# A change to a kernel

A Trainium2 kernel in raw Bass. Each change is traced through the code before it is run; then its result is given, and at the end why.

## The inputs

From the reference program:

~~~python
D_MODEL = 1024
BATCH = 1
SEQ = 1024
DEPTH = 1
N_MEM = 256
GDN_HEADS = 4
GDN_HEAD_DIM = 128
GDN_CONV = 4
GDN_CHUNK = 64
SWA_HEADS = 8
SWA_HEAD_DIM = 64
DILATED_BRANCHES = ((128, 1), (512, 4), (2048, 16))
SWA_BLOCK = 128
MEM_HEADS = 4
MEM_HEAD_DIM = D_MODEL // MEM_HEADS
D_FF = 2816
EPS = 1e-6
GDN_W = GDN_HEADS * GDN_HEAD_DIM
SWA_W = SWA_HEADS * SWA_HEAD_DIM
MIX_W = GDN_W + SWA_W
IN_SIZES = (GDN_W, GDN_W, GDN_W, GDN_W, GDN_HEADS, GDN_HEADS, SWA_W, SWA_W, SWA_W)
IN_COLS = sum(IN_SIZES)
IN_SPLITS = tuple(int(c) for c in np.cumsum(IN_SIZES)[:-1])
kernel_name = "hybrid_gdn_dilated_alibi_macaron_sandwich"
_drawn_inputs = setup_inputs
def setup_inputs(seed: int = 0) -> dict:
    key = jax.random.key(seed)
    ks = iter(jax.random.split(key, 40))
    nrm = lambda shape, fan_in: jax.random.normal(next(ks), shape, jnp.float32) * (fan_in ** -0.5)
    gain = lambda n: 1.0 + 0.05 * jax.random.normal(next(ks), (DEPTH, n), jnp.float32)
    x = jax.random.normal(next(ks), (BATCH, SEQ, D_MODEL), jnp.float32)
    mem = jax.random.normal(next(ks), (BATCH, N_MEM, D_MODEL), jnp.float32)
    a_log = jnp.log(jax.random.uniform(next(ks), (DEPTH, GDN_HEADS), jnp.float32, 1.0, 16.0))
    dt = jnp.exp(jax.random.uniform(next(ks), (DEPTH, GDN_HEADS), jnp.float32,
                                    np.log(1e-3), np.log(1e-1)))
    dt_bias = dt + jnp.log(-jnp.expm1(-dt))
    return {
        "x": x,
        "mem": mem,
        "ffn1_pre_g": gain(D_MODEL),
        "ffn1_w_gate": nrm((DEPTH, D_MODEL, D_FF), D_MODEL),
        "ffn1_w_up": nrm((DEPTH, D_MODEL, D_FF), D_MODEL),
        "ffn1_w_down": nrm((DEPTH, D_FF, D_MODEL), D_FF),
        "ffn1_post_g": gain(D_MODEL),
        "mix_pre_g": gain(D_MODEL),
        "w_in": nrm((DEPTH, D_MODEL, IN_COLS), D_MODEL),
        "gdn_conv_w": nrm((DEPTH, GDN_CONV, 3 * GDN_W), GDN_CONV),
        "gdn_a_log": a_log,
        "gdn_dt_bias": dt_bias,
        "gdn_norm_g": gain(GDN_HEAD_DIM),
        "w_out": nrm((DEPTH, MIX_W, D_MODEL), MIX_W),
        "mix_post_g": gain(D_MODEL),
        "mem_pre_g": gain(D_MODEL),
        "mem_kv_g": gain(D_MODEL),
        "mem_wq": nrm((DEPTH, D_MODEL, D_MODEL), D_MODEL),
        "mem_wk": nrm((DEPTH, D_MODEL, D_MODEL), D_MODEL),
        "mem_wv": nrm((DEPTH, D_MODEL, D_MODEL), D_MODEL),
        "mem_wo": nrm((DEPTH, D_MODEL, D_MODEL), D_MODEL),
        "mem_post_g": gain(D_MODEL),
        "ffn2_pre_g": gain(D_MODEL),
        "ffn2_w_gate": nrm((DEPTH, D_MODEL, D_FF), D_MODEL),
        "ffn2_w_up": nrm((DEPTH, D_MODEL, D_FF), D_MODEL),
        "ffn2_w_down": nrm((DEPTH, D_FF, D_MODEL), D_FF),
        "ffn2_post_g": gain(D_MODEL),
    }
def setup_inputs(seed=0):
    import zlib
    import numpy as np
    out = dict(_drawn_inputs(seed))
    spreads = {}
    factors = {'ffn2_pre_g': 2.937, 'ffn2_post_g': 4.208}
    for name, (base, spread) in spreads.items():
        noise = np.random.default_rng([zlib.crc32(name.encode()), seed]).standard_normal(out[name].shape)
        drawn = base * np.exp(spread * noise) if base else spread * noise
        out[name] = __import__('jax').numpy.asarray(drawn.astype(out[name].dtype))
    for name, factor in factors.items():
        out[name] = (out[name] * factor).astype(out[name].dtype)
    return out
~~~

## The kernel

This version passes the check below. Parts that the changes do not touch are left out, as marked.

~~~python
from contextlib import ExitStack
import math
import concourse.bass as bass
from concourse import mybir
F32 = mybir.dt.float32
F32R = mybir.dt.float32r
I32 = mybir.dt.int32
ACT = mybir.ActivationFunctionType
ALU = mybir.AluOpType
AXX = mybir.AxisListType.X
P = 128
D = 1024
S = 1024
NMEM = 256
DFF = 2816
KT = D // P
TOK = 512
HALVES = S // TOK
TT = TOK // P
FT = DFF // P
CHUNKS = (8, 7, 7)
assert sum(CHUNKS) == FT
EPS = 1e-6
GH, GD = 4, 128
AH, AD = 8, 64
GW = GH * GD
AB0 = 4 * GW
QB0 = AB0 + 2 * GH
LEVELS = (2, 4, 8, 16, 32, 64)
MH, MD = 4, 256
NEG = -1.0e30
FFN_STEPS = sum(CHUNKS) + len(CHUNKS) * (KT // 2)
GDN_STEPS = 2 * GW * 4 // (2 * P) // 2
ATT_STEPS = 3 * AH * AD // (2 * P)
MIX_STEPS = GDN_STEPS + 1 + ATT_STEPS + KT // 2
KV_STEPS = KT
MEM_STEPS = KT
FFN1_0 = 0
MIX_0 = FFN1_0 + HALVES * FFN_STEPS
KV_0 = MIX_0 + HALVES * MIX_STEPS
MEM_0 = KV_0 + KV_STEPS
FFN2_0 = MEM_0 + HALVES * MEM_STEPS
STEPS = FFN2_0 + HALVES * FFN_STEPS
PRE_TILES = (4, 4, 4, 4, 2, 4, 4, 4, 4)
PRE_BASE = [sum(PRE_TILES[:i]) for i in range(len(PRE_TILES))]
POSTS_BEFORE = (0, 0, 1, 2, 3, 4, 4, 5, 6)
N_SMALL = 12
N_IDENT = 4
N_CONST = 8 + 3 * (1 + len(LEVELS))
PT_N = (0, AH * TT)
def hybrid_layer(nc, t):
    ctx = ExitStack()
    with ctx:
        def sb(name, shape, dt=F32, scope=ctx):
            return scope.enter_context(nc.sbuf_tensor(name, shape, dt))
        def sem(name):
            return ctx.enter_context(nc.semaphore(name))
        x = sb("x", [P, S // P, D])
        w_raw = sb("w_raw", [P, 2, 2, KT, P])
        w_hi = sb("w_hi", [P, 2, 2, KT, P], F32R)
        w_lo = sb("w_lo", [P, 2, 2, KT, P], F32R)
        h_hi = sb("h_hi", [P, KT, TOK], F32R)
        h_lo = sb("h_lo", [P, KT, TOK], F32R)
        arena = sb("arena", [P, 16, 512])
        xn = arena[:, 0:8, :].rearrange("p (t c) n -> p t (c n)", t=TT)
        oT = arena[:, 8:16, :]
        ident = sb("ident", [P, P])
        ones = sb("ones", [P, P])
        tri_u = sb("tri_u", [P, P])
        tri_s = sb("tri_s", [P, P])
        m_lvl = sb("m_lvl", [P, 1 + len(LEVELS), P])
        g_pre = sb("g_pre", [P, 5, KT])
        conv_w = sb("conv_w", [P, 12, 4])
        carry = sb("carry", [P, 12, 3])
        ngain = sb("ngain", [P, 1])
        dt_row = sb("dt_row", [P, GH])
        neg_a = sb("neg_a", [P, GH])
        state = sb("state", [P, GH, GD])
        yconv = arena[:, 6:8, :]
        ssq_pre = sb("ssq_pre", [P, 34])
        rs_pre = sb("rs_pre", [P, 34])
        ssq_post = sb("ssq_post", [P, 32])
        rs_post = sb("rs_post", [P, 32])
        half_pow = sb("half_pow", [P, 8])
        sm = sb("sm", [P, 24, 16])
        def scoped(specs):
            with ExitStack() as s:
                return [sb(n, sh, dt, s) for n, sh, dt in specs]
        act_hi, act_lo, sg, prod = scoped([
            ("act_hi", [P, 8, TOK], F32R), ("act_lo", [P, 8, TOK], F32R),
            ("sg", [P, 2, TOK], F32), ("prod", [P, 2, TOK], F32)])
        cT, zT, kb0, vn0 = scoped([
            ("cT", [P, 12, TOK], F32), ("zT", [P, GH, TOK], F32),
            ("kb0", [P, 4, TOK], F32), ("vn0", [P, TT, TOK], F32)])
        qmT, kmT, vm, memx = scoped([
            ("qmT", [P, KT, TOK], F32), ("kmT", [P, KT, NMEM], F32),
            ("vm", [P, 2, D], F32), ("memx", [P, 2, D], F32)])
        kb1, vn1, qbT = cT[:, 0:4, :], cT[:, 4:8, :], cT[:, 8:12, :]
        kb = (kb0, kb1)
        vn = (vn0, vn1)
        def post_bufs(r):
            places = {1: (vn0[:, 0:2, :], vn0[:, 2:4, :], kb0[:, 0:2, :]),
                      2: (cT[:, 10:12, :], zT[:, 0:2, :], zT[:, 2:4, :]),
                      3: (vn0[:, 0:2, :], vn0[:, 2:4, :], arena[:, 4:6, :])}
            got = places.get(r, (arena[:, 6:8, :], arena[:, 2:4, :], arena[:, 0:2, :]))
            return [v.rearrange("p a n -> p (a n)") for v in got]
        onat = zT
        def rawc(par):
            return arena[:, 0:8, :].rearrange("p a n -> p (a n)")[:, par * 2 * (TOK + 3):(par + 1) * 2 * (TOK + 3)].rearrange(
                "p (b n) -> p b n", b=2)
        def ptm(hd):
            return arena[:, 4 + 2 * (hd % 2):6 + 2 * (hd % 2), :]
        accp = [[ctx.enter_context(nc.psum_tensor(f"acc{a}{b}", [P, 512], F32)) for b in range(2)]
                for a in range(2)]
        side = ctx.enter_context(nc.psum_tensor("side", [P, 4, 512], F32))
        pre_junk = side[:, 2:4, :].rearrange("p a n -> p (a n)")
        def front_bank(b):
            return accp[b // 2][b % 2]
        def chunk_of(l, b):
            return cT[:, b * GH:(b + 1) * GH, l * P:(l + 1) * P]
        QN, KN, DECAY, T_, U_, AU = 0, 1, 4, 9, 10, 11
        A_S = (12, 13)
        R_, VNEW = 14, 15
        def a_of(n):
            return (5, 7)[n % 2]
        def qk_of(n):
            return (6, 8)[n % 2]
        def kd_of(n):
            return (3, 2)[n % 2]
        def bank(n):
            if n % 2:
                return [side[:, 0, :], side[:, 1, :]], side[:, 2, :], side[:, 3, :]
            return [accp[0][0][:], accp[0][1][:]], accp[1][0][:], accp[1][1][:]
        LAST = ([FFN1_0 + (h + 1) * FFN_STEPS - 1 for h in range(HALVES)]
                + [MIX_0 + (h + 1) * MIX_STEPS - 1 for h in range(HALVES)]
                + [MEM_0 + (h + 1) * MEM_STEPS - 1 for h in range(HALVES)]
                + [FFN2_0 + (h + 1) * FFN_STEPS - 1 for h in range(HALVES)])
        PRE_GAIN = (0, 0, 1, 1, 4, 2, 2, 3, 3)
        const_in = sem("const_in")
        x_in = [sem("x_in0"), sem("x_in1")]
        mem_in = sem("mem_in")
        grow_in = sem("grow_in")
        mask_st = sem("mask_st")
        neg_rdy = sem("neg_rdy")
        w_landed = [sem("w_landed0"), sem("w_landed1")]
        w_hi_ok = sem("w_hi_ok")
        w_lo_ok = sem("w_lo_ok")
        w_used = sem("w_used")
        act_evac = sem("act_evac")
        acc_free = sem("acc_free")
        act_hi_ok = sem("act_hi_ok")
        act_lo_ok = sem("act_lo_ok")
        dve_seq = sem("dve_seq")
        pre_ssq = sem("pre_ssq")
        pre_v = sem("pre_v")
        pre_rs = sem("pre_rs")
        pre_xn = sem("pre_xn")
        pre_tr = sem("pre_tr")
        pre_hi = sem("pre_hi")
        pre_lo = sem("pre_lo")
        post_tr = sem("post_tr")
        post_ssq = sem("post_ssq")
        post_v = sem("post_v")
        post_rs = sem("post_rs")
        post_x = sem("post_x")
        conv_ok = sem("conv_ok")
        conv_silu = sem("conv_silu")
        delta = {n: sem("d_" + n) for n in (
            "ab_psum",
            "ab_sbuf",
            "ab_exp",
            "g_ready",
            "g_sums",
            "g_spread",
            "g_exp",
            "beta_decay",
            "tok_major",
            "squares",
            "sumsq",
            "meansq",
            "roots",
            "qk_normed",
            "beta_v",
            "decay_exp",
            "decay",
            "decay_masked",
            "kqT_psum",
            "kqT_sbuf",
            "kk_qk",
            "A_ready",
            "qk_masked",
# ... lines 192 to 209 left out
            "out_squares",
            "out_sumsq",
            "out_meansq",
            "out_roots",
            "out_normed",
            "outT_psum",
            "gated",
            "mix_hi",
            "mix_lo",
        )}
        attn = {n: sem("a_" + n) for n in (
            "v_psum",
            "v_sbuf",
            "distance",
            "log_count",
            "bias",
            "scores",
            "max",
            "neg_max",
            "probs",
            "pT_psum",
            "pT_sbuf",
            "out_psum",
            "out_sbuf",
            "outT_psum",
            "out_hi",
            "out_lo",
        )}
        memo = {n: sem("m_" + n) for n in (
            "v_psum",
            "v_sbuf",
            "scores",
            "neg_max",
            "probs",
            "probs_normed",
            "pT_psum",
            "pT_sbuf",
            "out_psum",
            "out_hi",
            "out_lo",
        )}
        out_ok = sem("out_ok")
        def wcols(w, c0, nk=KT, r0=0):
            return w[0][r0:r0 + nk * P, c0].rearrange("(k p) n -> p k n", p=P)
        def pairs_of(buf, s, second):
            return buf.rearrange("p (g t) -> p g t", t=2 * s)[:, :, s * second:s * second + s]
        def bc_h(v):
            return v.unsqueeze(2).to_broadcast([P, GH, P])
        def bc_m(m):
            return m.unsqueeze(1).to_broadcast([P, GH, P])
        def steps(eng, first, n, body):
            pairs = n // 2
            peeled = pairs if pairs < 2 else int(first == 0)
            for k in range(2 * peeled):
                body(first + k, k, (first + k) % 2)
            if peeled < pairs:
                with eng.Fori(peeled, pairs) as i:
                    body(i * 2 + first, i * 2, first % 2)
                    body(i * 2 + (first + 1), i * 2 + 1, (first + 1) % 2)
            if n % 2:
                body(first + n - 1, n - 1, (first + n - 1) % 2)
        SK = (len(CHUNKS) - 1) * (KT // 2)
        def ffn_skip(base_skip, h, c):
            return base_skip + h * SK + max(0, c - 1) * (KT // 2)
        FFN1_SKIP, MID_SKIP = 0, HALVES * SK
        FFN2_SKIP = MID_SKIP
        FSTEP = [sum(CHUNKS[:c]) + c * (KT // 2) for c in range(len(CHUNKS))]
        block = ctx.enter_context(nc.Block())
        @block.sync
        def _(sp):
            def load(p, par, blocks):
                if not isinstance(p, int) or p >= 2:
                    sp.wait_ge(w_lo_ok, p - 1)
                for dst, src in blocks:
                    sp.dma_start(dst, src).then_inc(w_landed[par], 16)
            def pair(par, nk, a, b):
                return [(w_raw[:, par, 0, 0:nk, :], a), (w_raw[:, par, 1, 0:nk, :], b)]
            def cols(j, k, base=0):
                if isinstance(j, int):
                    return slice(base + (2 * j + k) * P, base + (2 * j + k + 1) * P)
                return bass.ds(j * (2 * P) + (base + k * P), P)
            def ffn(p0, wg, wu, wd, before=None):
                f0 = 0
                for c, nf in enumerate(CHUNKS):
                    def up(p, j, par, f0=f0):
                        cs = slice((f0 + j) * P, (f0 + j + 1) * P) if isinstance(j, int) else bass.ds(j * P + f0 * P, P)
                        load(p, par, pair(par, KT, wcols(wg, cs), wcols(wu, cs)))
                    def down(p, j, par, f0=f0, nf=nf):
                        load(p, par, pair(par, nf, wcols(wd, cols(j, 0), nf, f0 * P),
                                          wcols(wd, cols(j, 1), nf, f0 * P)))
                    if p0 == 0 and c == 0:
                        for k in range(TT):
                            sp.dma_start(x[:, k, :], t["x"][0][k * P:(k + 1) * P, :]).then_inc(x_in[0], 16)
                        up(0, 0, 0)
                        up(1, 1, 1)
                        for k in range(TT, S // P):
                            sp.dma_start(x[:, k, :], t["x"][0][k * P:(k + 1) * P, :]).then_inc(x_in[1], 16)
                        steps(sp, 2, nf - 2, lambda p, j, par: up(p, j + 2, par))
                    else:
                        steps(sp, p0 + FSTEP[c], nf, up)
                    steps(sp, p0 + FSTEP[c] + nf, KT // 2, down)
                    f0 += nf
            def plain(p0, n, w, base=0):
                steps(sp, p0, n, lambda p, j, par: load(p, par, pair(
                    par, KT, wcols(w, cols(j, 0, base)), wcols(w, cols(j, 1, base)))))
            for h in range(HALVES):
                ffn(FFN1_0 + h * FFN_STEPS, t["ffn1_w_gate"], t["ffn1_w_up"], t["ffn1_w_down"])
            for h in range(HALVES):
                p0 = MIX_0 + h * MIX_STEPS
                plain(p0, GDN_STEPS, t["w_in"])
                p = p0 + GDN_STEPS
                ab = wcols(t["w_in"], slice(AB0, AB0 + 2 * GH))
# ... lines 322 to 339 left out
            def keep(ins):
                n_mask[0] += 1
                ins.then_inc(mask_st, 1)
                pool.wait_ge(mask_st, n_mask[0])
# ... lines 344 to 366 left out
            def roots(ssq, rs, n0, n, own, own_n, done, scale=1.0 / D, eps=EPS):
                pool.tensor_scalar(rs[:, n0:n0 + n], ssq[:, n0:n0 + n], scale, eps, ALU.mult, ALU.add).then_inc(own, 1)
                pool.wait_ge(own, own_n)
                pool.tensor_tensor(rs[:, n0:n0 + n], rs[:, n0:n0 + n], half_pow[:, 0:n], ALU.pow).then_inc(done, 1)
            def pre(q):
                pool.wait_ge(pre_ssq, PRE_BASE[q] + PRE_TILES[q])
                roots(ssq_pre, rs_pre, PRE_BASE[q], PRE_TILES[q], pre_v, q + 1, pre_rs)
# ... lines 374 to 407 left out
                def output_roots(l):
                    n = h * TT + l
                    pool.wait_ge(delta["out_sumsq"], n + 1)
                    pool.tensor_scalar(sm[:, 14, 0:4], sm[:, 14, 4:8], 1.0 / GD, EPS, ALU.mult, ALU.add).then_inc(delta["out_meansq"], 1)
                    pool.wait_ge(delta["out_meansq"], n + 1)
                    pool.tensor_tensor(sm[:, 14, 8:12], sm[:, 14, 0:4], half_pow[:, 0:4], ALU.pow).then_inc(delta["out_roots"], 1)
# ... lines 414 to 417 left out
                    def block_of_a(v):
                        pool.tensor_tensor(arena[:, A_S[v % 2], :].rearrange("p (h c) -> p h c", h=GH),
                                           arena[:, a_of(n), :].rearrange("p (h c) -> p h c", h=GH),
                                           bc_m(m_lvl[:, v + 1, :]), ALU.mult).then_inc(delta["A_block"], 1)
# ... lines 422 to 478 left out
        def _(pe):
            def mm3(out, hi, lo, xh, xl, nk):
                for k in range(nk):
                    pe.matmul(out, hi[:, k, :], xh[:, k, :], start=(k == 0), stop=False)
                    pe.matmul(out, hi[:, k, :], xl[:, k, :], start=False, stop=False)
                    last = pe.matmul(out, lo[:, k, :], xh[:, k, :], start=False, stop=(k == nk - 1))
                return last
            def step(p, par, xh, xl, nk, n=TOK, blocks=2):
                pe.wait_ge(w_lo_ok, p + 1)
                if not isinstance(p, int) or p >= 2:
                    pe.wait_ge(acc_free, p - 1)
                for b in range(blocks):
                    last = mm3(accp[par][b][:, 0:n], w_hi[:, par, b], w_lo[:, par, b], xh, xl, nk)
                last.then_inc(w_used, 1)
# ... lines 493 to 502 left out
            def pre(q):
                for k in range(KT):
                    pre_k(q, k)
            def operand(q):
                pe.wait_ge(pre_lo, (q + 1) * KT)
            def post_tile(r, k):
                if k == 0:
                    pe.wait_ge(acc_free, LAST[r] + 1)
                elif k >= 2:
                    pe.wait_ge(post_x, r * TT + k - 1)
                for d in range(KT):
                    last = pe.transpose(side[:, 2 * (k % 2) + d // 4, (d % 4) * P:(d % 4 + 1) * P],
                                        oT[:, d, k * P:(k + 1) * P], ident[:])
                last.then_inc(post_tr, 1)
# ... lines 517 to 529 left out
            def h_step(p, j, par):
                step(p, par, h_hi, h_lo, KT)
            def ffn(p0, u0, r_prev, q_next):
                for c, nf in enumerate(CHUNKS):
                    first = p0 + FSTEP[c]
                    if c == 0 and r_prev is not None:
                        for k in range(TT):
                            h_step(first + k, k, (first + k) % 2)
                            post_tile(r_prev, k)
                        steps(pe, first + TT, nf - TT, h_step)
                    else:
                        steps(pe, first, nf, h_step)
                    u0 += nf
                    first += nf
                    if c == len(CHUNKS) - 1 and q_next is not None:
                        for j in range(KT // 2):
                            pre_k(q_next, 2 * j)
                            pre_k(q_next, 2 * j + 1)
                            if j:
                                step(first + j, (first + j) % 2, act_hi, act_lo, nf)
                            else:
                                first_down(first, nf, u0)
                    else:
                        first_down(first, nf, u0)
                        steps(pe, first + 1, KT // 2 - 1, lambda p, j, par: step(p, par, act_hi, act_lo, nf))
                return u0
            def heads(buf):
                return buf.rearrange("p (h c) -> p h c", h=GH)
# ... lines 558 to 566 left out
                def to_tokens(l, b):
                    for hd in range(GH):
                        last = pe.transpose(front_bank(b)[:, hd * P:(hd + 1) * P], chunk_of(l, b)[:, hd, :], ident[:])
                    last.then_inc(delta["tok_major"], 1)
                def to_channels(n, b, src):
                    for hd in range(GH):
                        last = pe.transpose(front_bank(b)[:, hd * P:(hd + 1) * P], arena[:, src, hd * P:(hd + 1) * P], ident[:])
                    last.then_inc(delta["kqT_psum"], 1)
# ... lines 575 to 605 left out
                def output_tr(l):
                    n = h * TT + l
                    pe.wait_ge(delta["out_normed"], n + 1)
                    for hd in range(GH):
                        last = pe.transpose(side[:, 3, hd * P:(hd + 1) * P], chunk_of(l, 2)[:, hd, :], ident[:])
                    last.then_inc(delta["outT_psum"], 1)
# ... lines 612 to 692 left out
                def key_tiles(u, g):
                    return range(g * TT, min(h * TT + u % TT + 1, (g + 1) * TT))
                def p_transposed(u, g):
                    n = h * len(units) + u
                    pbuf = arena[:, 4 + 2 * (n % 2):6 + 2 * (n % 2), :].rearrange("p a (c q) -> p (a c) q", q=P)
                    for c in key_tiles(u, g):
                        last = pe.transpose(bank(n)[1][:, (c % TT) * P:(c % TT + 1) * P], pbuf[:, c, :], ident[:])
                    last.then_inc(attn["pT_psum"], 1)
# ... lines 701 to 805 left out
            def kv_step(p, j, par):
                step(p, par, h_hi[:, :, 0:NMEM], h_lo[:, :, 0:NMEM], KT, NMEM)
# ... lines 808 to 840 left out
        def _(act):
            def prep(p, par):
                if isinstance(p, int) and p >= STEPS:
                    return
                act.wait_ge(w_landed[par], (p // 2 + 1) * 32 if isinstance(p, int) else p * 16 + (32 - 16 * par))
                if not isinstance(p, int) or p >= 2:
                    act.wait_ge(w_used, p - 1)
                act.activation(w_hi[:, par].rearrange("p b k n -> p (b k n)"),
                               w_raw[:, par].rearrange("p b k n -> p (b k n)"), ACT.Copy).then_inc(w_hi_ok, 1)
            def copy2(out, in_, s):
                act.activation(out, in_, ACT.Copy).then_inc(s, 1)
            def pre_a(q):
                n0, nt = PRE_BASE[q], PRE_TILES[q]
                if q == 4:
                    act.wait_ge(mem_in, 16)
                if q < 2:
                    act.wait_ge(x_in[q], 16 * TT)
                if POSTS_BEFORE[q]:
                    act.wait_ge(post_x, POSTS_BEFORE[q] * TT)
                for k in range(nt):
                    src = memx[:, k, :] if q == 4 else x[:, (TT * (q % 2) if q < 4 else TT * ((q + 1) % 2)) + k, :]
                    if n0 + k:
                        act.wait_ge(pre_ssq, n0 + k)
                    act.activation(pre_junk, src, ACT.Square, accum_out=ssq_pre[:, n0 + k:n0 + k + 1]).then_inc(pre_ssq, 1)
            def pre_k(q, k):
                w = PRE_TILES[q] * P
                act.wait_ge(pre_tr, q * KT + k + 1)
                act.activation(h_hi[:, k, 0:w], side[:, k % 4, 0:w], ACT.Copy,
                               scale=g_pre[:, PRE_GAIN[q], k:k + 1]).then_inc(pre_hi, 1)
            def pre_b(q):
                for k in range(KT):
                    pre_k(q, k)
            def post_tile(r, k):
                n = r * TT + k
                act.wait_ge(post_tr, n + 1)
                if n:
                    act.wait_ge(post_ssq, n)
                act.activation(post_bufs(r)[2], side[:, 2 * (k % 2):2 * (k % 2) + 2, :].rearrange("p a n -> p (a n)"),
                               ACT.Square, accum_out=ssq_post[:, n:n + 1]).then_inc(post_ssq, 1)
            def ffn(p0, r_prev, q_next):
                for c, nf in enumerate(CHUNKS):
                    def up(p, j, par, prep_at=1):
                        if prep_at == 1:
                            prep(p + 1, 1 - par)
                        act.wait_ge(w_used, p + 1)
                        act.activation(sg[:, par, :], accp[par][0][:], ACT.Silu).then_inc(act_evac, 1)
                        act.wait_ge(acc_free, p + 1)
                        dst = act_hi[:, j, :] if isinstance(j, int) else act_hi[:, bass.ds(j, 1), :].rearrange("p a n -> p (a n)")
                        act.activation(dst, prod[:, par, :], ACT.Copy).then_inc(act_hi_ok, 1)
                        if prep_at == 2:
                            prep(p + 2, par)
                    def down(p, j, par):
                        prep(p + 1, 1 - par)
                        if c == 0:
                            act.wait_ge(w_used, p + 1)
                            dst = oT[:, 2 * j, :] if isinstance(j, int) else oT[:, bass.ds(j * 2, 1), :].rearrange("p a n -> p (a n)")
                            act.activation(dst, accp[par][0][:], ACT.Copy).then_inc(act_evac, 1)
                    first = p0 + FSTEP[c]
                    if c == 0 and r_prev is not None:
                        prep(first + 1, 1 - first % 2)
                        for k in range(TT):
                            up(first + k, k, (first + k) % 2, 2 if k < TT - 1 else 0)
                            post_tile(r_prev, k)
                        steps(act, first + TT, nf - TT, lambda p, j, par: up(p, j + TT, par))
                    else:
                        if c == len(CHUNKS) - 1 and q_next is not None:
                            pre_a(q_next)
                        steps(act, first, nf, up)
                    first += nf
                    if c == len(CHUNKS) - 1:
                        for k in range(KT // 2):
                            if q_next is not None:
                                pre_k(q_next, 2 * k)
                                pre_k(q_next, 2 * k + 1)
                            down(first + k, k, (first + k) % 2)
                    else:
                        steps(act, first, KT // 2, down)
            def plain(p0, n, dst, cols=TOK, r_prev=None, q_next=None, ahead=False, two=False):
                def body(p, j, par, prep_at=1):
                    if prep_at == 1:
                        prep(p + 1, 1 - par)
                    act.wait_ge(w_used, p + 1)
                    d = dst[:, 2 * j, 0:cols] if isinstance(j, int) else dst[:, bass.ds(j * 2, 1), 0:cols].rearrange("p a n -> p (a n)")
                    act.activation(d, accp[par][0][:, 0:cols], ACT.Copy).then_inc(act_evac, 1)
                    if prep_at == 2:
                        prep(p + 2, par)
                if two:
                    if not ahead:
                        prep(p0 + 1, 1 - p0 % 2)
                    for k in range(n):
                        body(p0 + k, k, (p0 + k) % 2, 2)
                        if r_prev is not None:
                            post_tile(r_prev, k)
                        elif k == 0:
                            pre_a(q_next)
                elif q_next is None and not ahead:
                    steps(act, p0, n, body)
                else:
                    for k in range(n):
                        if q_next is not None and k == n // 2:
                            pre_a(q_next)
                        body(p0 + k, k, (p0 + k) % 2, 0 if ahead and k == 0 else 1)
            def mix_in(h):
                p0 = MIX_0 + h * MIX_STEPS
                prep(p0 + 1, 1 - p0 % 2)
                for j in range(6):
                    p, n = p0 + j, h * 6 + j
                    par = p % 2
                    act.wait_ge(w_used, p + 1)
                    raw = rawc(par)
                    act.activation(raw[:, 0, 3:3 + TOK], accp[par][0][:], ACT.Copy)
                    act.activation(raw[:, 1, 3:3 + TOK], accp[par][1][:], ACT.Copy).then_inc(act_evac, 1)
                    prep(p + 2, par)
                    act.wait_ge(conv_ok, n + 1)
                    act.activation(cT[:, 2 * j:2 * j + 2, :], yconv, ACT.Silu).then_inc(conv_silu, 1)
                    if j < TT:
                        post_tile(1 + h, j)
                for j in range(2):
                    p = p0 + 6 + j
                    par = p % 2
                    act.wait_ge(w_used, p + 1)
                    act.activation(zT[:, 2 * j, :], accp[par][0][:], ACT.Silu)
                    act.activation(zT[:, 2 * j + 1, :], accp[par][1][:], ACT.Silu).then_inc(act_evac, 1)
                    prep(p + 2, par)
                p = p0 + GDN_STEPS
                act.wait_ge(w_used, p + 1)
                act.activation(arena[0:8, 14, :], accp[p % 2][0][0:8, :], ACT.Copy).then_inc(act_evac, 1)
# ... lines 968 to 1009 left out
                    act.activation(chunk_of(l, 1), chunk_of(l, 0), ACT.Square).then_inc(delta["out_squares"], 1)
            def att(h):
                act.wait_ge(delta["gated"], (h + 1) * TT)
                act.activation(h_hi[:, 0:4, :], zT[:], ACT.Copy).then_inc(delta["mix_hi"], 1)
                for l in range(TT):
                    act.wait_ge(attn["v_psum"], h * TT + l + 1)
                    copy2(vn[h][:, l, :], side[:, 2 + l % 2, :], attn["v_sbuf"])
                n_units = AH * TT
                def exp(u):
                    n = h * n_units + u
                    nk = h * TT + u % TT + 1
                    pb = arena[:, 4 + 2 * (n % 2):6 + 2 * (n % 2), :].rearrange("p a n -> p (a n)")
                    act.wait_ge(attn["neg_max"], n + 1)
                    act.activation(pb[:, 0:nk * P], pb[:, 0:nk * P], ACT.Exp, bias=sm[:, 19, n % 2:n % 2 + 1], scale=AD ** -0.5,
                                   accum_out=sm[:, 20, n % 4:n % 4 + 1]).then_inc(attn["probs"], 1)
                exp(0)
                for u in range(n_units):
                    n = h * n_units + u
                    nk = h * TT + u % TT + 1
                    if u + 1 < n_units:
                        exp(u + 1)
                    tb = arena[:, 8 + 2 * (n % 2):10 + 2 * (n % 2), :]
                    _, ptb, _ = bank(n)
                    for g in range(h + 1):
                        m = min(nk - g * TT, TT) * P
                        act.wait_ge(attn["pT_psum"], PT_N[h] + (h + 1) * u + g + 1)
                        copy2(tb[:, g, 0:m], ptb[:, 0:m], attn["pT_sbuf"])
                for b in range(4):
                    act.wait_ge(attn["outT_psum"], h * 4 + b + 1)
                    act.activation(h_hi[:, 4 + b, :], side[:, b % 2, :], ACT.Copy).then_inc(attn["out_hi"], 1)
            def mem(h):
                n_units = MH * TT
                def exp(u):
                    n = h * n_units + u
                    act.wait_ge(memo["neg_max"], n + 1)
                    act.activation(arena[:, u % 2, 0:NMEM], side[:, u % 2, 0:NMEM], ACT.Exp, bias=sm[:, 19, n % 2:n % 2 + 1],
                                   scale=MD ** -0.5, accum_out=sm[:, 20, n % 2:n % 2 + 1]).then_inc(memo["probs"], 1)
                exp(0)
                for u in range(n_units):
                    n = h * n_units + u
                    hd, i = u // TT, u % TT
                    if u + 1 < n_units:
                        exp(u + 1)
                    act.wait_ge(memo["pT_psum"], n + 1)
                    act.activation(ptm(hd)[:, :, i * P:(i + 1) * P], side[:, 2 + u % 2, 0:NMEM].rearrange("p (c q) -> p c q", c=2),
                                   ACT.Copy).then_inc(memo["pT_sbuf"], 1)
                    if i == TT - 1:
                        for d in range(2):
                            o = h * 8 + 2 * hd + d
                            act.wait_ge(memo["out_psum"], o + 1)
                            act.activation(h_hi[:, 2 * hd + d, :], accp[d][0][:], ACT.Copy).then_inc(memo["out_hi"], 1)
            act.dma_start(g_pre[:, 0, :], t["ffn1_pre_g"][0].rearrange("(k p) -> p k", p=P)).then_inc(const_in, 16)
            act.dma_start(g_pre[:, 1, :], t["mix_pre_g"][0].rearrange("(k p) -> p k", p=P)).then_inc(const_in, 16)
            act.dma_start(g_pre[:, 2, :], t["mem_pre_g"][0].rearrange("(k p) -> p k", p=P)).then_inc(const_in, 16)
            act.dma_start(g_pre[:, 3, :], t["ffn2_pre_g"][0].rearrange("(k p) -> p k", p=P)).then_inc(const_in, 16)
            act.dma_start(g_pre[:, 4, :], t["mem_kv_g"][0].rearrange("(k p) -> p k", p=P)).then_inc(const_in, 16)
            for j in range(4):
                act.dma_start(conv_w[:, :, j], t["gdn_conv_w"][0][j].rearrange("(k p) -> p k", p=P)).then_inc(const_in, 16)
            act.dma_start(ngain[:], t["gdn_norm_g"][0].rearrange("(p a) -> p a", a=1)).then_inc(const_in, 16)
            act.dma_start(dt_row[:], t["gdn_dt_bias"][0].partition_broadcast(P)).then_inc(const_in, 16)
            act.dma_start(neg_a[:], t["gdn_a_log"][0].partition_broadcast(P)).then_inc(const_in, 16)
            pre_a(0)
            prep(0, 0)
            act.wait_ge(const_in, 16 * N_SMALL)
            pre_b(0)
            ffn(FFN1_0, None, 1)
            ffn(FFN1_0 + FFN_STEPS, 0, 2)
            act.activation(neg_a[:], neg_a[:], ACT.Exp).then_inc(neg_rdy, 1)
            for h in range(HALVES):
                p0 = MIX_0 + h * MIX_STEPS
                mix_in(h)
                gdn(h)
                p = p0 + GDN_STEPS + 1
                plain(p, 2, qbT)
                plain(p + 2, 2, kb[h])
                plain(p + 4, 2, arena[:, 8:12, :])
                att(h)
                plain(p + ATT_STEPS, KT // 2, oT, q_next=3 + h)
                pre_b(3 + h)
            plain(KV_0, KT // 2, kmT, NMEM, r_prev=3, two=True)
            plain(KV_0 + KT // 2, KT // 2, qmT, NMEM, q_next=5, ahead=True, two=True)
            for h in range(HALVES):
                p0 = MEM_0 + h * MEM_STEPS
                if h == 0:
                    for c in range(2):
                        act.wait_ge(memo["v_psum"], c + 1)
                        copy2(vm[:, c, :], side[:, 2 * c:2 * c + 2, :].rearrange("p a n -> p (a n)"), memo["v_sbuf"])
                    pre_b(5)
                plain(p0, KT // 2, qmT, r_prev=4 if h else None, ahead=(h == 0), two=(h == 1))
                mem(h)
                plain(p0 + KT // 2, KT // 2, oT, q_next=6 + h, ahead=(h == 1))
                pre_b(6 + h)
            ffn(FFN2_0, 5, 8)
            ffn(FFN2_0 + FFN_STEPS, 6, None)
            for k in range(TT):
                post_tile(7, k)
        @block.vector
        def _(dve):
            n_seq = [0]
            def link(ins):
                n_seq[0] += 1
                ins.then_inc(dve_seq, 1)
                dve.wait_ge(dve_seq, n_seq[0])
            def prep(p, par):
                if isinstance(p, int) and p >= STEPS:
                    return
                dve.wait_ge(w_hi_ok, p + 1)
                dve.tensor_tensor(w_lo[:, par].rearrange("p b k n -> p (b k n)"),
                                  w_raw[:, par].rearrange("p b k n -> p (b k n)"),
                                  w_hi[:, par].bitcast(F32).rearrange("p b k n -> p (b k n)"),
                                  ALU.subtract).then_inc(w_lo_ok, 1)
            def lo_of(out, src, hi, s):
                dve.tensor_tensor(out, src, hi.bitcast(F32), ALU.subtract).then_inc(s, 1)
            def pre_a(q):
                n0, nt = PRE_BASE[q], PRE_TILES[q]
                if POSTS_BEFORE[q]:
                    dve.wait_ge(post_x, POSTS_BEFORE[q] * TT)
                dve.wait_ge(pre_rs, q + 1)
                for k in range(nt):
                    src = memx[:, k, :] if q == 4 else x[:, (TT * (q % 2) if q < 4 else TT * ((q + 1) % 2)) + k, :]
                    dve.tensor_scalar(xn[:, k, :], src, rs_pre[:, n0 + k:n0 + k + 1], None, ALU.mult).then_inc(pre_xn, 1)
            def pre_k(q, k):
                w = PRE_TILES[q] * P
                dve.wait_ge(pre_hi, q * KT + k + 1)
                dve.scalar_tensor_tensor(out=h_lo[:, k, 0:w], in0=side[:, k % 4, 0:w], scalar=g_pre[:, PRE_GAIN[q], k:k + 1],
                                         in1=h_hi[:, k, 0:w].bitcast(F32), op0=ALU.mult, op1=ALU.subtract).then_inc(pre_lo, 1)
            def pre_b(q):
                for k in range(KT):
                    pre_k(q, k)
# ... lines 1139 to 1150 left out
            def ffn(p0, skip, h, u0, r_prev, q_next):
                for c, nf in enumerate(CHUNKS):
                    sk = ffn_skip(skip, h, c)
                    def up(p, j, par, prep_at=1):
                        if prep_at == 1:
                            prep(p + 1, 1 - par)
                        dve.wait_ge(act_evac, p + (1 - sk))
                        dve.tensor_tensor(prod[:, par, :], accp[par][1][:], sg[:, par, :], ALU.mult).then_inc(acc_free, 1)
                        dve.wait_ge(act_hi_ok, j + (u0 + 1))
                        dst = act_lo[:, j, :] if isinstance(j, int) else act_lo[:, bass.ds(j, 1), :].rearrange("p a n -> p (a n)")
                        hi = act_hi[:, j, :] if isinstance(j, int) else act_hi[:, bass.ds(j, 1), :].rearrange("p a n -> p (a n)")
                        dve.tensor_tensor(dst, prod[:, par, :], hi.bitcast(F32), ALU.subtract).then_inc(act_lo_ok, 1)
                        if prep_at == 2:
                            prep(p + 2, par)
                    def down(p, j, par):
                        prep(p + 1, 1 - par)
                        dve.wait_ge(w_used, p + 1)
                        def ot(k):
                            return oT[:, 2 * j + k, :] if isinstance(j, int) else oT[:, bass.ds(j * 2 + k, 1), :].rearrange("p a n -> p (a n)")
                        if c == 0:
                            dve.wait_ge(act_evac, p + (1 - sk))
                            dve.tensor_copy(ot(1), accp[par][1][:]).then_inc(acc_free, 1)
                        else:
                            dve.tensor_tensor(ot(0), accp[par][0][:], ot(0), ALU.add)
                            dve.tensor_tensor(ot(1), accp[par][1][:], ot(1), ALU.add).then_inc(acc_free, 1)
                    first = p0 + FSTEP[c]
                    if c == 0 and r_prev is not None:
                        prep(first + 1, 1 - first % 2)
                        for k in range(TT):
                            up(first + k, k, (first + k) % 2, 2 if k < TT - 1 else 0)
                            post_tile(r_prev, k)
                        steps(dve, first + TT, nf - TT, lambda p, j, par: up(p, j + TT, par))
                    else:
                        if c == len(CHUNKS) - 1 and q_next is not None:
                            pre_a(q_next)
                        steps(dve, first, nf, up)
                    u0 += nf
                    first += nf
                    if c == len(CHUNKS) - 1:
                        for k in range(KT // 2):
                            if q_next is not None:
                                pre_k(q_next, 2 * k)
                                pre_k(q_next, 2 * k + 1)
                            down(first + k, k, (first + k) % 2)
                    else:
                        steps(dve, first, KT // 2, down)
                return u0
            def plain(p0, n, dst, cols=TOK, r_prev=None, q_next=None, ahead=False, two=False):
                def body(p, j, par, prep_at=1):
                    if prep_at == 1:
                        prep(p + 1, 1 - par)
                    dve.wait_ge(act_evac, p + (1 - MID_SKIP))
                    d = dst[:, 2 * j + 1, 0:cols] if isinstance(j, int) else dst[:, bass.ds(j * 2 + 1, 1), 0:cols].rearrange("p a n -> p (a n)")
                    dve.tensor_copy(d, accp[par][1][:, 0:cols]).then_inc(acc_free, 1)
                    if prep_at == 2:
                        prep(p + 2, par)
                if two:
                    if not ahead:
                        prep(p0 + 1, 1 - p0 % 2)
                    for k in range(n):
                        body(p0 + k, k, (p0 + k) % 2, 2)
                        if r_prev is not None:
                            post_tile(r_prev, k)
                        elif k == 0:
                            pre_a(q_next)
                elif q_next is None and not ahead:
                    steps(dve, p0, n, body)
                else:
                    for k in range(n):
                        if q_next is not None and k == n // 2:
                            pre_a(q_next)
                        body(p0 + k, k, (p0 + k) % 2, 0 if ahead and k == 0 else 1)
            def mix_in(h):
                p0 = MIX_0 + h * MIX_STEPS
                prep(p0 + 1, 1 - p0 % 2)
                for j in range(6):
                    p, n = p0 + j, h * 6 + j
                    par = p % 2
                    raw = rawc(par)
                    ct = slice(2 * j, 2 * j + 2)
                    if n:
                        dve.wait_ge(conv_ok, n)
                    link(dve.tensor_copy(raw[:, :, 0:3], carry[:, ct, :]))
                    dve.wait_ge(act_evac, p + 1 - MID_SKIP)
                    dve.tensor_copy(carry[:, ct, :], raw[:, :, TOK:TOK + 3]).then_inc(acc_free, 1)
                    dve.wait_ge(acc_free, p + 1)
                    if n:
                        dve.wait_ge(conv_silu, n)
                    for tap in range(4):
                        for b in range(2):
                            w = conv_w[:, 2 * j + b, tap:tap + 1]
                            if tap == 0:
                                i = dve.tensor_scalar(yconv[:, b, :], raw[:, b, 0:TOK], w, None, ALU.mult)
                            else:
                                i = dve.scalar_tensor_tensor(out=yconv[:, b, :], in0=raw[:, b, tap:tap + TOK], scalar=w,
                                                             in1=yconv[:, b, :], op0=ALU.mult, op1=ALU.add)
                            if b == 1 and tap < 3:
                                link(i)
                    i.then_inc(conv_ok, 1)
                    prep(p + 2, par)
                    if j < TT:
                        post_tile(1 + h, j)
                for j in range(2):
                    p = p0 + 6 + j
                    dve.wait_ge(act_evac, p + 1 - MID_SKIP)
                    dve.tensor_scalar(zT[:, 2 * j:2 * j + 2, :], zT[:, 2 * j:2 * j + 2, :], ngain[:], None, ALU.mult).then_inc(acc_free, 1)
                    prep(p + 2, p % 2)
                p = p0 + GDN_STEPS
                dve.wait_ge(act_evac, p + 1 - MID_SKIP)
                dve.tensor_copy(arena[0:8, 15, :], arena[0:8, 14, :]).then_inc(acc_free, 1)
            def hv(i):
                return arena[:, i, :].rearrange("p (h c) -> p h c", h=GH)
            def sv(b):
                return side[:, b, :].rearrange("p (h c) -> p h c", h=GH)
# ... lines 1265 to 1297 left out
                def fv(b):
                    return front_bank(b)[:].rearrange("p (h c) -> p h c", h=GH)
# ... lines 1300 to 1413 left out
                    i_.then_inc(attn["max"], 1)
                    dve.wait_ge(attn["max"], n + 1)
                    mx = sm[:, 18, 2 * (n % 2):2 * (n % 2) + 1]
                    if h:
                        link(dve.tensor_tensor(mx, mx, sm[:, 18, 2 * (n % 2) + 1:2 * (n % 2) + 2], ALU.max))
                    dve.tensor_scalar(sm[:, 19, n % 2:n % 2 + 1], mx, -(AD ** -0.5), None, ALU.mult).then_inc(attn["neg_max"], 1)
                def fin(u):
                    n = h * n_units + u
                    hd, i = u // TT, u % TT
                    dve.wait_ge(attn["probs"], n + 1)
                    link(dve.reciprocal(sm[:, 22, n % 4:n % 4 + 1], sm[:, 20, n % 4:n % 4 + 1]))
                    dve.wait_ge(attn["out_psum"], n + 1)
                    dve.tensor_scalar(onat[:, i, hd * AD:(hd + 1) * AD], bank(n)[2][:, 0:AD], sm[:, 22, n % 4:n % 4 + 1],
                                      None, ALU.mult).then_inc(attn["out_sbuf"], 1)
                smax(0)
                smax(1)
                for u in range(n_units):
                    if u + 2 < n_units:
                        smax(u + 2)
                    fin(u)
                for b in range(4):
                    dve.wait_ge(attn["out_hi"], h * 4 + b + 1)
                    lo_of(h_lo[:, 4 + b, :], side[:, b % 2, :], h_hi[:, 4 + b, :], attn["out_lo"])
            def mem(h):
                n_units = MH * TT
                def mx(u):
                    n = h * n_units + u
                    dve.wait_ge(memo["scores"], n + 1)
                    link(dve.tensor_reduce(sm[:, 18, n % 2:n % 2 + 1], side[:, u % 2, 0:NMEM], AXX, ALU.max))
                    dve.tensor_scalar(sm[:, 19, n % 2:n % 2 + 1], sm[:, 18, n % 2:n % 2 + 1], -(MD ** -0.5), None, ALU.mult).then_inc(memo["neg_max"], 1)
                def normed(u):
                    n = h * n_units + u
                    dve.wait_ge(memo["probs"], n + 1)
                    link(dve.reciprocal(sm[:, 22, n % 2:n % 2 + 1], sm[:, 20, n % 2:n % 2 + 1]))
                    dve.tensor_scalar(arena[:, u % 2, 0:NMEM], arena[:, u % 2, 0:NMEM], sm[:, 22, n % 2:n % 2 + 1], None, ALU.mult).then_inc(memo["probs_normed"], 1)
                mx(0)
                mx(1)
                normed(0)
                for u in range(n_units):
                    hd, i = u // TT, u % TT
                    if u + 1 < n_units:
                        normed(u + 1)
                    if u + 2 < n_units:
                        mx(u + 2)
                    if i == TT - 1:
                        for d in range(2):
                            o = h * 8 + 2 * hd + d
                            dve.wait_ge(memo["out_hi"], o + 1)
                            lo_of(h_lo[:, 2 * hd + d, :], accp[d][0][:], h_hi[:, 2 * hd + d, :], memo["out_lo"])
            pre_a(0)
            prep(0, 0)
            dve.wait_ge(const_in, 16 * N_SMALL)
            pre_b(0)
            u0 = ffn(FFN1_0, FFN1_SKIP, 0, 0, None, 1)
            u0 = ffn(FFN1_0 + FFN_STEPS, FFN1_SKIP, 1, u0, 0, 2)
            dve.wait_ge(mask_st, N_CONST)
            for h in range(HALVES):
                p = MIX_0 + h * MIX_STEPS + GDN_STEPS + 1
                mix_in(h)
                gdn(h)
                plain(p, 2, qbT)
                log_counts(h, 0)
                plain(p + 2, 2, kb[h])
                log_counts(h, 1)
                plain(p + 4, 2, arena[:, 8:12, :])
                att(h)
                plain(p + ATT_STEPS, KT // 2, oT, q_next=3 + h)
                pre_b(3 + h)
            plain(KV_0, KT // 2, kmT, NMEM, r_prev=3, two=True)
            plain(KV_0 + KT // 2, KT // 2, qmT, NMEM, q_next=5, ahead=True, two=True)
            pre_b(5)
            for h in range(HALVES):
                p0 = MEM_0 + h * MEM_STEPS
                plain(p0, KT // 2, qmT, r_prev=4 if h else None, ahead=(h == 0), two=(h == 1))
                mem(h)
                plain(p0 + KT // 2, KT // 2, oT, q_next=6 + h, ahead=(h == 1))
                pre_b(6 + h)
            u0 = ffn(FFN2_0, FFN2_SKIP, 0, u0, 5, 8)
            u0 = ffn(FFN2_0 + FFN_STEPS, FFN2_SKIP, 1, u0, 6, None)
            for k in range(TT):
                post_tile(7, k)
_INS = ["x", "mem", "ffn1_pre_g", "ffn1_w_gate", "ffn1_w_up", "ffn1_w_down", "ffn1_post_g",
        "mix_pre_g", "w_in", "gdn_conv_w", "gdn_a_log", "gdn_dt_bias", "gdn_norm_g", "w_out", "mix_post_g",
        "mem_pre_g", "mem_kv_g", "mem_wq", "mem_wk", "mem_wv", "mem_wo", "mem_post_g",
        "ffn2_pre_g", "ffn2_w_gate", "ffn2_w_up", "ffn2_w_down", "ffn2_post_g"]
def kernel(**inputs):
    import numpy as np
    import concourse.bacc as bacc
    from concourse.bass_utils import run_bass_kernel_spmd
    nc = bacc.Bacc("TRN2", target_bir_lowering=False, num_devices=1)
    arrays, aps = {}, {}
    for name in _INS:
        a = np.ascontiguousarray(inputs[name])
        arrays["in_" + name] = a
        aps[name] = nc.dram_tensor("in_" + name, a.shape, mybir.dt.from_np(a.dtype), kind="ExternalInput").ap()
    aps["out"] = nc.dram_tensor("out_x", (1, S, D), F32, kind="ExternalOutput").ap()
    with nc.allow_non_contiguous_dma(reason="small gains, channels onto partitions"):
        hybrid_layer(nc, aps)
    got = run_bass_kernel_spmd(nc, [arrays], core_ids=[0])
    return got.results[0]["out_x"]
~~~

## The check

Each version is built for the chip and then run in the instruction-level simulator with its race detector on. The run must end, and the outputs must be finite and agree with the reference within bounds. A version can fail by a data race, a semaphore race, a deadlock, NaN or inf, wrong values, a read of memory that it has not written, or a refusal by the build. The simulator fills memory that was never written with NaN and refuses most reads of bytes that still belong to an earlier tile.

## Change 1, to the kernel above

~~~diff
--- before.py
+++ after.py
@@ -44,7 +44,7 @@
 PRE_TILES = (4, 4, 4, 4, 2, 4, 4, 4, 4)
 PRE_BASE = [sum(PRE_TILES[:i]) for i in range(len(PRE_TILES))]
 POSTS_BEFORE = (0, 0, 1, 2, 3, 4, 4, 5, 6)
-N_SMALL = 12
+N_SMALL = 11
 N_IDENT = 4
 N_CONST = 8 + 3 * (1 + len(LEVELS))
 PT_N = (0, AH * TT)
@@ -137,6 +137,7 @@
                 + [FFN2_0 + (h + 1) * FFN_STEPS - 1 for h in range(HALVES)])
         PRE_GAIN = (0, 0, 1, 1, 4, 2, 2, 3, 3)
         const_in = sem("const_in")
+        gain_in = sem("gain_in")
         x_in = [sem("x_in0"), sem("x_in1")]
         mem_in = sem("mem_in")
         grow_in = sem("grow_in")
@@ -1058,7 +1059,11 @@
                             o = h * 8 + 2 * hd + d
                             act.wait_ge(memo["out_psum"], o + 1)
                             act.activation(h_hi[:, 2 * hd + d, :], accp[d][0][:], ACT.Copy).then_inc(memo["out_hi"], 1)
-            act.dma_start(g_pre[:, 0, :], t["ffn1_pre_g"][0].rearrange("(k p) -> p k", p=P)).then_inc(const_in, 16)
+            act.dma_start(g_pre[:, 0, :], t["ffn1_pre_g"][0].rearrange("(k p) -> p k", p=P)).then_inc(gain_in, 16)
+            pre_a(0)
+            prep(0, 0)
+            act.wait_ge(gain_in, 16)
+            pre_b(0)
             act.dma_start(g_pre[:, 1, :], t["mix_pre_g"][0].rearrange("(k p) -> p k", p=P)).then_inc(const_in, 16)
             act.dma_start(g_pre[:, 2, :], t["mem_pre_g"][0].rearrange("(k p) -> p k", p=P)).then_inc(const_in, 16)
             act.dma_start(g_pre[:, 3, :], t["ffn2_pre_g"][0].rearrange("(k p) -> p k", p=P)).then_inc(const_in, 16)
@@ -1068,12 +1073,9 @@
             act.dma_start(ngain[:], t["gdn_norm_g"][0].rearrange("(p a) -> p a", a=1)).then_inc(const_in, 16)
             act.dma_start(dt_row[:], t["gdn_dt_bias"][0].partition_broadcast(P)).then_inc(const_in, 16)
             act.dma_start(neg_a[:], t["gdn_a_log"][0].partition_broadcast(P)).then_inc(const_in, 16)
-            pre_a(0)
-            prep(0, 0)
-            act.wait_ge(const_in, 16 * N_SMALL)
-            pre_b(0)
             ffn(FFN1_0, None, 1)
             ffn(FFN1_0 + FFN_STEPS, 0, 2)
+            act.wait_ge(const_in, 16 * N_SMALL)
             act.activation(neg_a[:], neg_a[:], ACT.Exp).then_inc(neg_rdy, 1)
             for h in range(HALVES):
                 p0 = MIX_0 + h * MIX_STEPS
@@ -1462,11 +1464,12 @@
                             lo_of(h_lo[:, 2 * hd + d, :], accp[d][0][:], h_hi[:, 2 * hd + d, :], memo["out_lo"])
             pre_a(0)
             prep(0, 0)
-            dve.wait_ge(const_in, 16 * N_SMALL)
+            dve.wait_ge(gain_in, 16)
             pre_b(0)
             u0 = ffn(FFN1_0, FFN1_SKIP, 0, 0, None, 1)
             u0 = ffn(FFN1_0 + FFN_STEPS, FFN1_SKIP, 1, u0, 0, 2)
             dve.wait_ge(mask_st, N_CONST)
+            dve.wait_ge(const_in, 16 * N_SMALL)
             for h in range(HALVES):
                 p = MIX_0 + h * MIX_STEPS + GDN_STEPS + 1
                 mix_in(h)
~~~

### Trace

1. The hunks in order:
   - `N_SMALL` goes from 12 to 11.
   - A new semaphore `gain_in` is added.
   - On ScalarE, the load of `g_pre[:, 0, :]` increments `gain_in`. `pre_a(0)`, `prep(0, 0)`, a wait `gain_in` >= 16 and `pre_b(0)` now stand before the other small loads.
   - The old block with the `const_in` wait is removed. `act.wait_ge(const_in, 16 * N_SMALL)` now stands after both `ffn` calls of FFN1.
   - On VectorE, the wait before `pre_b(0)` becomes `gain_in` >= 16. The `const_in` wait moves after both FFN1 `ffn` calls.

2. Counts. `const_in` is incremented by `g_pre` rows 1 to 4 (4 loads), `conv_w` (4), `ngain`, `dt_row` and `neg_a` (3). That makes 11 loads and 176, and 16 * 11 = 176. `gain_in` has one load and two waits for 16. Each wait needs the full total of its semaphore, so no partial count from different loads can satisfy it.

3. Does the new order on ScalarE block? `pre_a(0)` waits `x_in[0]` >= 64, fed by four loads from the sync engine. `prep(0, 0)` waits `w_landed[0]` >= 32, fed by `up(0, 0, 0)` with no wait for p = 0. `pre_b(0)` waits `pre_tr` from TensorE, which follows `xn` from VectorE and `pre_rs` from the Pool engine. None of the printed lines in that chain waits on `const_in`. The small loads are issued later, and their waiters on ScalarE and VectorE come after that issue. No cycle appears.

4. Row 0 of `g_pre`. `pre_k(0, k)` reads `g_pre[:, PRE_GAIN[0], k:k + 1]`, row 0, as `scale` on ScalarE and as `scalar` on VectorE. Both engines wait `gain_in` >= 16 first. This is ordered. The later loads write rows 1 to 4 only, so they do not overlap these reads.

5. Which rows are read between `pre_b(0)` and the moved wait? The removed wait covered all five rows, so each FFN1 call needs checking against `PRE_GAIN = (0, 0, 1, 1, 4, 2, 2, 3, 3)`.
   - `ffn(FFN1_0, None, 1)` has q_next = 1. In its last chunk it runs `pre_k(1, 0)` to `pre_k(1, 7)`. `PRE_GAIN[1]` = 0, so row 0 is read, which is covered.
   - `ffn(FFN1_0 + FFN_STEPS, 0, 2)` has q_next = 2. With c = 2, the loop over `KT // 2` = 4 runs `pre_k(2, 0)` to `pre_k(2, 7)`. `PRE_GAIN[2]` = 1, so `g_pre[:, 1, 0:1]` to `g_pre[:, 1, 7:8]` are read.

6. Who orders row 1 before those reads? Its writer is `act.dma_start(g_pre[:, 1, :], ...).then_inc(const_in, 16)`. On ScalarE, `pre_k(2, 0)` waits only `pre_tr` >= 17, a TensorE count that follows `xn` and transposes. `up`, `down`, `prep` and `pre_a(2)` wait on `w_used`, `acc_free`, `w_landed`, `post_x`, `pre_ssq` and similar. None of these is raised by the row 1 load. The ScalarE `const_in` wait comes only after this call returns.

7. Does issuing the load from ScalarE itself order it? The load precedes the reads on that queue. The Trainium skill's page on DMA bandwidth and descriptors says that the data has landed only once the full completion increment has arrived, and that intermediate or queue order is no substitute. Issue order therefore leaves the write unordered with the `activation` that reads `scale`.

8. The same on VectorE. `pre_k(2, k)` reads `g_pre[:, 1, k:k + 1]` in `scalar_tensor_tensor` after `pre_hi` >= 17 + k. `pre_hi` comes from the ScalarE activation, which has no order with the load either. VectorE's `const_in` wait also stands after this `ffn`.

9. Could the value be wrong in the simulated run? The second half's last chunk starts after dozens of weight steps, so the small load will very probably have landed. Values would then be correct, with neither NaN nor an unwritten read. The missing edge does not depend on that timing, and a detector that follows semaphores meets it.

10. Remaining users. `neg_a` is read by the `Exp` after ScalarE's new wait. `conv_w` and `ngain` are read in `mix_in` after VectorE's wait. Rows 2, 3 and 4 are read for q >= 4, after both waits. These are all ordered. Parts of the Pool and TensorE streams, `post_tile`, TensorE's `pre_k` and others are left out. A `const_in` wait there could only matter by chaining into `pre_tr`, and no printed line shows one.

11. Weighing. Counts, deadlock and row 0 close. The one open access is row 1 of `g_pre`, read by `pre_k(2, k)` on ScalarE and then VectorE before any wait on `const_in`. The forecast is a data race between the load of `mix_pre_g` and the activation in `pre_k(2, 0)`, with wrong values only a remote alternative.

Verdict before the run: it fails with a data race (chance of passing: 5 in 100).

### Result

The version failed with a data race.

~~~text
RaceCondition: Single-core race (core 0)
READ(g_pre) without proper synchronization with prior op WRITE(g_pre) that updates const_in to 16, but this READ only waited on const_in >= 0. The prior op is SDMA packets on HWDGE queue of Activation (qActDynamicHW) engines 0,1,2,3,4,5,6,7,8,9,10,11,12,13,14,15 (#1 on engine 0).
Prior Instruction I-12265 : ACT DMACopy out=[dt.float32@g_pre_set+8:[[40, 128], [1, 8], [1, 1]]] in=[dt.float32@in_mix_pre_g_set:[[1, 128], [128, 8], [1, 1]]] queue=qActDynamicHW mode=Copy oob_is_err=True cce_op=AluOpType.bypass single_packet=False ant_dge_precooked=True  update:S[const_in]+=16
Current Instruction I-12875 : ACT Activation wait:S[pre_tr]>=17 out=[dt.float32r@h_hi_set:[[4096, 128], [1, 512]]] in=[dt.float32@side_set:[[2048, 128], [1, 512]], 0, dt.float32@g_pre_set+8:[[40, 128], [1, 1]], 0] func=ActivationFunctionType.Copy  update:S[pre_hi]++1
~~~

## Trying a fix

Steps 5 and 6 found it: `g_pre_set+8` is row 1, written by the `in_mix_pre_g` load on `const_in` and read by `pre_k(2, 0)` at `pre_tr` >= 17. Moving each `const_in` wait before the second FFN1 call also covers VectorE's read, step 8.

~~~diff
--- before.py
+++ after.py
@@ -1075,6 +1075,6 @@
             act.dma_start(neg_a[:], t["gdn_a_log"][0].partition_broadcast(P)).then_inc(const_in, 16)
             ffn(FFN1_0, None, 1)
+            act.wait_ge(const_in, 16 * N_SMALL)
             ffn(FFN1_0 + FFN_STEPS, 0, 2)
-            act.wait_ge(const_in, 16 * N_SMALL)
             act.activation(neg_a[:], neg_a[:], ACT.Exp).then_inc(neg_rdy, 1)
             for h in range(HALVES):
@@ -1468,7 +1468,7 @@
             pre_b(0)
             u0 = ffn(FFN1_0, FFN1_SKIP, 0, 0, None, 1)
+            dve.wait_ge(const_in, 16 * N_SMALL)
             u0 = ffn(FFN1_0 + FFN_STEPS, FFN1_SKIP, 1, u0, 0, 2)
             dve.wait_ge(mask_st, N_CONST)
-            dve.wait_ge(const_in, 16 * N_SMALL)
             for h in range(HALVES):
                 p = MIX_0 + h * MIX_STEPS + GDN_STEPS + 1
~~~

Both engines now wait for all 11 loads, 176, before any read of row 1, while `pre_b(0)` and the first `ffn` still need only row 0. The loads are issued before the first `ffn` on ScalarE and wait on nothing, so no deadlock is added. The remaining risk is a reader of `g_pre`, `dt_row` or `neg_a` in left-out lines that relied on the early wait; such readers likely stand after FFN1. Chance of passing: 93 in 100.

The patched version passed the check.

The pass confirms that the order added before the second FFN1 call suffices in the simulator; the patched version was not run on a chip. The patch cures the fault and keeps the early start on row 0. It gives up only letting other small loads land during the second `ffn` call. VectorE's moved wait was not tested alone: its row 1 reads also follow ScalarE's through `pre_hi`. The forecast's placing of left-out readers after FFN1 was a guess.

## Why change 1 failed

The rule that decides the case comes from the message and the Trainium skill's DMA page: data is known to have landed only at the full completion count, so being issued earlier on the ScalarE queue does not put the load's write before a later `activation` that reads the row.

Before the change, `const_in` >= 16 * 12 = 192 stood before `pre_b(0)` on both engines, so all five rows of `g_pre` had landed before any gain was read.

On a chip the order is missing as well, but the FFN steps in between make a late landing improbable. Whether a run would be harmed is not settled (not run).

The trace in hindsight. Step 5 decided it, by running `PRE_GAIN` through both FFN1 calls, and steps 6 and 7 hold. The count in step 2 holds too. The VectorE read of step 8 is not in the message; in the patched version it is ordered by VectorE's own wait, and also through `pre_hi` after ScalarE's. Step 10 noted that left-out Pool and TensorE lines could have chained into `pre_tr`. Its "could only matter" is too narrow: a `const_in` wait there could also reach ScalarE through another count that it waits for before the read, such as `w_used`. Step 10 also names no reader of `dt_row`, which is not in the printed lines. The result settles that no such chain orders the reported read. Step 9's remark that the values would be correct was not tested, since the run stopped at the race.

To carry over. When one wait that covers several small DMA loads is split or moved later, list every read between the old and the new place, resolving table indices such as `PRE_GAIN[q]` for each call, and check that a completion wait covering each row comes before the read, either on the reading engine or on another engine whose later semaphore increment the reader waits for.
